# A change to a kernel

A Trainium2 kernel in raw Bass. Each change is traced through the code before it is run; then its result is given, and at the end why.

## The inputs

From the reference program:

~~~python
D_MODEL = 1024
BATCH = 1
SEQ = 256
DEPTH = 2
N_MEM = 256
RMS_EPS = 1e-6
N_SUBNORMS = 6
ML_HEADS = 4
ML_QK_DIM = D_MODEL // 2 // ML_HEADS
ML_V_DIM = D_MODEL // ML_HEADS
ML_CHUNK = 64
ML_GATE_CAP = 15.0
ML_IN_WIDTH = 2 * ML_HEADS * ML_QK_DIM + 2 * D_MODEL + 2 * ML_HEADS
SB_HEADS = 16
SB_HEAD_DIM = D_MODEL // SB_HEADS
SB_BLOCK = 128
XA_HEADS = 4
XA_HEAD_DIM = D_MODEL // XA_HEADS
D_FF = -(-8 * D_MODEL // (3 * 256)) * 256
N_ML_LAYERS = (DEPTH + 1) // 2
N_SB_LAYERS = DEPTH // 2
DEPTH_2 = 1
CHUNK = 64
Q_BLOCK = 128
EPS = 1e-6
HG_HEADS = 4
HG_DK = 128
HG_DV = 128
HG_WIDTH = HG_HEADS * HG_DK
FOX_HEADS = 8
FOX_DH = 64
FOX_WIDTH = FOX_HEADS * FOX_DH
MEM_HEADS = 4
MEM_DH = 128
MEM_WIDTH = MEM_HEADS * MEM_DH
N_BRANCH = 3
D_FF_2 = 2816
CONV_W = 3
IN_SPLITS = (HG_WIDTH, HG_WIDTH, HG_WIDTH, HG_WIDTH,
             FOX_WIDTH, FOX_WIDTH, FOX_WIDTH, FOX_HEADS,
             MEM_WIDTH, N_BRANCH * D_MODEL)
_drawn_inputs = setup_inputs
def setup_inputs(seed=0):
    out = dict(first_inputs(seed))
    for name, value in second_inputs(seed + 1).items():
        if name != "x":
            out[name + "_2"] = value
    return out
def setup_inputs(seed=0):
    import zlib
    import numpy as np
    out = dict(_drawn_inputs(seed))
    spreads = {}
    factors = {'ml_head_gain': 2.983,
     'mem_2': 2.677,
     'norm_mix_g_2': 8.0,
     'norm_mem_g_2': 8.0,
     'hgrn_lb_logits_2': 8.0,
     'hgrn_norm_g_2': 8.0,
     'fox_f_bias_2': 8.0,
     'fox_q_norm_g_2': 8.0,
     'fox_k_norm_g_2': 8.0,
     'mem_q_norm_g_2': 8.0,
     'mem_k_norm_g_2': 8.0,
     'norm_ffn_g_2': 8.0,
     'ffn_conv_b_2': 27.442}
    for name, (base, spread) in spreads.items():
        noise = np.random.default_rng([zlib.crc32(name.encode()), seed]).standard_normal(out[name].shape)
        drawn = base * np.exp(spread * noise) if base else spread * noise
        out[name] = __import__('jax').numpy.asarray(drawn.astype(out[name].dtype))
    for name, factor in factors.items():
        out[name] = (out[name] * factor).astype(out[name].dtype)
    return out
~~~

## The kernel

This version passes the check below. Parts that the changes do not touch are left out, as marked.

~~~python
from contextlib import ExitStack
import concourse.bass as bass
from concourse import mybir
ALU = mybir.AluOpType
ACT = mybir.ActivationFunctionType
AX = mybir.AxisListType
F32 = mybir.dt.float32
BF16 = mybir.dt.bfloat16
F32R = mybir.dt.float32r
U8 = mybir.dt.uint8
EPS = 1e-6
BIG = -1.0e30
# ... lines 13 to 17 left out
NRAW = 3
NSP = 4
NAMES = """
K_act K_dve V_act V_dve act_step constants dve_step f_act f_cols f_conv f_first f_gate f_hi f_lo f_prod
f_tap2 f_up fb_in fx_e fx_m fx_p fx_pa fx_pd fx_s fx_t fx_v g1_in g2_in g3_in gains gains_T gate gb_in h_A
h_A01m h_cp h_d h_e h_f h_m1 h_m2 h_n h_o h_q h_r h_sq h_z half_sq heads_T heads_a heads_d heads_n hg_act
# ... lines 24 to 35 stand in the diff
        ("lb_e", 1)),
        "m2_act": (("mk_act", 1), ("mv_act", 1), ("h_ln", 1), ("hi_act", 1), ("fq_act", 1), ("fk_act", 1), ("h_A01",
        1), ("f_ln", 1), ("fv_act", 1), ("mq_act", 1)),
        "m2_dve": (("mk_dve", 1), ("mv_dve", 1), ("h_k", 1), ("h_G", 1), ("hi_dve", 1), ("fq_dve", 1), ("fk_dve", 1),
# ... lines 40 to 47 left out
        self.n, self.of, self.raw, self.hi, self.lo = n, of, raw, hi, lo
class Chunk:
    def __init__(self, n, src, view, pieces, tm_no, cut):
        self.n, self.src, self.view, self.pieces, self.tm_no, self.cut = n, src, view, pieces, tm_no, cut
        self.end = pieces[-1].n + 1
class Rows:
    def __init__(self, h, l, sem, need):
        self.h, self.l, self.sem, self.need, self.met = h, l, sem, need, 0
# ... lines 56 to 60 left out
def build_program(nc, I, out):
    ctx = ExitStack()
    with ctx:
        def sb(name, shape, dt=F32):
            return ctx.enter_context(nc.sbuf_tensor(name, shape, dt))
        ps = ctx.enter_context(nc.psum_tensor("ps", [128, 8, 512], F32))
# ... lines 67 to 71 left out
        RR = sb("RR", [128, 11264], F32R)
        Kx = sb("Kx", [128, 8, 256])
        Vx = sb("Vx", [128, NT, D])
        grow = sb("grow", [128, 4, D])
        ident = sb("ident", [128, 128])
        identb = sb("identb", [128, 128], BF16)
# ... lines 78 to 85 stand in the diff
        gcol = sb("gcol", [128, 240])
        mhalf = sb("mhalf", [128, 8])
        st = sb("st", [128, 592])
        gb = sb("gb", [128, 4])
        fcr = sb("fcr", [8, 256])
        ar = sb("ar", [128, 13056])
        def reg(off, n):
            return ar[:, off:off + n]
# ... lines 94 to 111 left out
        def two(x):
            return x.rearrange("p (a c) -> p a c", a=2)
# ... lines 114 to 123 left out
        C = {}
        order = []
        pieces = []
        def chunk(name, src, cut):
            n = len(order)
            cols, kt = src.shape[1], src.shape[0] // 128
            view = raw[:, n % NRAW, 0:kt * cols].rearrange("p (k c) -> p k c", c=cols)
            if kt * cols <= 1024:
                views = [view]
            elif cut == "c":
                views = [view[:, :, 0:cols // 2], view[:, :, cols // 2:cols]]
            else:
                views = [view[:, 0:kt // 2, :], view[:, kt // 2:kt, :]]
            mine = []
            for v in views:
                p, k, c = len(pieces), v.shape[1], v.shape[2]
                mine.append(Piece(p, n, v, whi[:, p % NSP, 0:k * c].rearrange("p (k c) -> p k c", c=c),
                                  wlo[:, p % NSP, 0:k * c].rearrange("p (k c) -> p k c", c=c)))
                pieces.append(mine[-1])
            C[name] = Chunk(n, src, view, mine, sum(x.cut == "k" for x in order) + 1, cut)
            order.append(C[name])
# ... lines 145 to 165 left out
        W = I["ml_w_in"][0]
# ... lines 167 to 185 left out
        ffn_block(0, I["ffn_w_gate_up"][0], I["ffn_w_down"][0])
        values_chunk(1, 0, "a")
        values_chunk(1, 0, "b")
        W = I["sb_w_qkv"][0]
# ... lines 190 to 199 stand in the diff
        values_chunk(1, 1, "b")
        fm_block("xq1_", I["xa_w_q"][1], 0, 4)
        out_block("xo1_", I["xa_w_o"][1])
        tm_block("mk", I["mem_kv_w_2"][0], 0)
        ffn_block(1, I["ffn_w_gate_up"][1], I["ffn_w_down"][1])
        tm_block("mv", I["mem_kv_w_2"][0], 512)
        W = I["w_in_2"][0]
# ... lines 207 to 220 left out
        def end(name):
            return C[name].end
        S = {}
        for name in NAMES.split():
            S[name] = ctx.enter_context(nc.semaphore(name))
        before = {}
# ... lines 227 to 231 left out
        def at(name, n):
            return S[name], before.get(name, 0) + n
# ... lines 234 to 254 left out
        PT_of = [[reg(b + 1536 + 512 * i, 512).rearrange("p (m t) -> p m t", m=2) for i in range(2)] for b in (1536, 1536, 5120)]
        f_tmp = [reg(512 * i, 512) for i in range(2)]
        f_prod = [reg(1024 + 512 * i, 512) for i in range(2)]
        f_sum = [reg(2048 + 512 * i, 512) for i in range(2)]
        qT = reg(0, 2048).rearrange("p (k t) -> p k t", k=8)
        kT = reg(2048, 2048).rearrange("p (k t) -> p k t", k=8)
# ... lines 261 to 266 stand in the diff
        mv = Vx[:, 1, :].rearrange("p (t d) -> p t d", t=2)
        hq, hf, hk, hG = (reg(1024 * i, 1024).rearrange("p (h t) -> p h t", h=4) for i in range(4))
        KQ = [reg(4096, 1024), reg(1024, 1024)]
        Am = reg(5120, 1024).rearrange("p (g t) -> p g t", g=8)
        A01 = reg(6144, 512).rearrange("p (h t) -> p h t", h=4)
        hi = reg(6656, 1024).rearrange("p (t d) -> p t d", t=2)
# ... lines 273 to 291 left out
            return x.rearrange("p (b h l) -> p b h l", h=2, l=L)[:, :, 1, :]
        def early(x, L):
            return x.rearrange("p (b h l) -> p b h l", h=2, l=L)[:, :, 0, :]
        def half_bank(k, banks):
# ... lines 296 to 315 stand in the diff
                    if X.met <= k:
                        pe.wait_ge(X.sem, X.need[k])
                        X.met = k + 1
                    for part in ("hi", "lo") if k == 0 else ("lo", "hi"):
                        if part == "hi":
                            m = pe.matmul(two(ps[:, bank, :]), p.hi[:, k, :], XT2[:, k, :, :], start=k == 0, stop=k == 7)
                        else:
                            pe.matmul(ps[:, bank, 0:256], p.lo[:, k, :], X.h[:, k, :], start=False, stop=False)
                m.then_inc(S["w_used"], 1)
            def tm(name, X, k0, K, banks, second=None):
                for t in range(NT):
                    if t and second:
# ... lines 328 to 350 stand in the diff
                for j in range(n):
                    o, c = ps[0:m, bank, 256 * j:256 * j + 256], slice(m * j, m * j + m)
                    for k in range(8):
                        pe.matmul(o, p.hi[:, k, c], X.h[:, k, :], start=k == 0, stop=False)
                        pe.matmul(o, p.hi[:, k, c], X.l[:, k, :], start=False, stop=False)
                        t = pe.matmul(o, p.lo[:, k, c], X.h[:, k, :], start=False, stop=k == 7)
                t.then_inc(S["w_used"], 1)
            def turn(src, nk, sem, need, banks, done, own=False):
                for t in range(NT):
                    pe.wait_ge(*at(sem, need[t]))
# ... lines 361 to 371 left out
            def keys(l, j, bank, M):
                fm(f"K{l}_{j}", M, bank)
            def values(l, j, half, M, banks=(6, 7)):
                tm(f"V{l}_{j}{half}", M, 4 * (half == "b"), 8, banks)
            def out_chunk(name, i, X, second=None):
                tm(f"{name}{i}", X, 4 * (i // 2), 8, (i % 2, 2 + i % 2), second)
# ... lines 378 to 511 left out
            for h in (1, 2, 3, 0):
# ... lines 513 to 519 left out
                sel = selr[:, h:h + 1].to_broadcast([128, 128])
                pe.matmul(ps[:, b, 0:256], sel, lg, start=False, stop=False, skip_group_check=True)
                pe.matmul(ps[:, b, 256:384], sel, lg[:, 128:256], start=False, stop=True,
                          skip_group_check=True).then_inc(S["ml_log"], 1)
# ... lines 524 to 545 left out
            M = Rows(memTh, memTl, S["m_lo"], [k + 1 for k in range(8)])
            pe.wait_ge(S["m_lo"], 8)
            pe.wait_ge(*at("v_ones", 1))
# ... lines 549 to 562 left out
            pe.wait_ge(S["K_act"], 1)
# ... lines 564 to 572 left out
            pe.wait_ge(S["V_dve"], 1)
            pe.wait_ge(S["V_act"], 1)
# ... lines 575 to 584 left out
            pe.wait_ge(S["K_act"], 3)
            feed_forward(0, X)
            values(1, 0, "a", M)
            tm_tile("V1_0b", M, 4, 8, 6, 0)
            X = norm_rows(3)
            tm_tile("V1_0b", M, 4, 8, 7, 1)
            sb_O = Rows(Tiles([Hr[i // 2][:, i % 2, :] for i in range(6)] + [XTh[:, 6, :], XTh[:, 7, :]]),
# ... lines 592 to 686 stand in the diff
            tm_tile("V1_1b", M, 4, 8, 6, 0)
            X = norm_rows(4)
            tm_tile("V1_1b", M, 4, 8, 7, 1)
            def mem2_half(part):
                if part == 0:
                    pe.wait_ge(S["V_dve"], 4)
                    pe.wait_ge(S["V_act"], 4)
# ... lines 694 to 708 left out
            pe.wait_ge(X.sem, X.need[2])
# ... lines 710 to 713 left out
            def level(j, i):
                n = 128 if i == 7 else 64
                b0 = 4 + 2 * (j % 2)
                if i == 7:
                    pe.wait_ge(*at("h_k", 1))
                    pe.wait_ge(S["h_q"], 2)
                    pair = [(k8[:, g, :], q8[:, g, :]) for g in range(8)]
                else:
# ... lines 722 to 729 left out
                    pair = [(g, late(g, 1 << i)) for g in g8]
# ... lines 731 to 791 left out
            def fox_pair(g, j):
                n = 2 * g + j
                both = [(ps[:, 4 + 2 * j + i, :], slice(64 * i, 64 * i + 64)) for i in range(2)]
                for i, (o, r) in enumerate(both):
                    sel = selr[:, 2 * n + i:2 * n + i + 1].to_broadcast([128, 128])
# ... lines 797 to 812 left out
            def fox_values(g):
                pe.wait_ge(S["fx_pa"], 2 * g + 2)
                pe.wait_ge(S["fx_pd"], 2 * g + 2)
                for h4 in range(4):
                    h, c = 4 * g + h4, 256 * (h4 // 2)
                    o = ps[64 * (h % 2):64 * (h % 2) + 64, 4, :]
                    pe.matmul(o[:, c:c + 256], fv[:, 0, 64 * h:64 * h + 64], PTf[:, h4, 0:256], start=True, stop=False,
                              skip_group_check=True)
# ... lines 821 to 913 left out
        def scalar_program(act):
            made = [0]
            own = [0]
            def hi_to(n):
                while made[0] < min(n, len(pieces)):
                    p = pieces[made[0]]
                    if p.n == 0:
                        act.wait_ge(S["w_first"], 16)
                    elif p.n == 1 or pieces[p.n - 1].of != p.of:
                        act.wait_ge(S[f"w_raw{p.of % NRAW}"], 16 * (p.of // NRAW + 1))
                    if p.n >= NSP:
                        act.wait_ge(S["w_used"], p.n - NSP + 1)
                    act.activation(p.hi, p.raw, ACT.Copy).then_inc(S["w_hi"], 1)
                    made[0] += 1
            def past(name):
                hi_to(end(name) + NSP)
            def step(i):
                own[0] += 1
                i.then_inc(S["act_step"], 1)
                return own[0]
# ... lines 934 to 944 left out
            def norm_hi(no, g):
                for k in range(8):
# ... lines 947 to 950 left out
                    act.activation(XTh[:, k, :], ps[:, b, 256 * half:256 * half + 256], ACT.Copy,
                                   scale=g[:, k:k + 1]).then_inc(S["n_hi"], 1)
            def mem_hi(i, part, g):
                for k in range(4):
# ... lines 955 to 958 left out
                    act.activation(memTh[:, 4 * part + k, :], ps[:, b, 256 * half:256 * half + 256], ACT.Copy,
                                   scale=g[:, 4 * part + k:4 * part + k + 1]).then_inc(S["m_hi"], 1)
            def post_squares(i, first, second):
                for t in range(NT):
                    sem, v = (first, second)[t]
# ... lines 964 to 966 left out
            def evac(dst, name, bank, sem, t=1):
                act.wait_ge(*((S["w_used"], end(name)) if t else (S["tm_first"], C[name].tm_no)))
                act.activation(dst, ps[:, bank, :], ACT.Copy).then_inc(S[sem], 1)
# ... lines 970 to 973 left out
            def exps(l, h, scale):
                act.wait_ge(S["xm"], 4 * l + h + 1)
                nm, ns, sm, ri = xa_st[l][h]
                for t in range(NT):
                    e = act.activation(P_of[l][h % 3][:, t, :], ps[:, 4 + h % 2, 256 * t:256 * t + 256], ACT.Exp,
                                       bias=ns[:, t:t + 1], scale=scale, accum_out=sm[:, t:t + 1])
# ... lines 980 to 1002 left out
            def feed_forward(f):
                def hidden(j):
# ... lines 1005 to 1010 left out
                    for i in range(2):
                        k = 2 * j + i
                        c = act.activation(two(tmp)[:, i, :], two(f_sum[j % 2])[:, i, :], ACT.Identity,
                                           scale=taps(2, k), bias=taps(3, k))
# ... lines 1015 to 1094 left out
            act.wait_ge(S["w_used"], end("K0_1"))
            act.activation(Kx[:, 2:4, :], two(ps[:, 1, :]), ACT.Copy).then_inc(S["K_act"], 1)
# ... lines 1097 to 1099 left out
            for k in range(8):
# ... lines 1101 to 1104 left out
                act.activation(XTh[:, k, :], ps[:, b, 256 * half:256 * half + 256], ACT.Copy,
                               scale=g[:, k:k + 1]).then_inc(S["z_hi"], 1)
# ... lines 1107 to 1113 left out
            act.wait_ge(S["w_used"], end("K0_3"))
            act.activation(Kx[:, 6:8, :], two(ps[:, 5, :]), ACT.Copy).then_inc(S["K_act"], 1)
# ... lines 1116 to 1125 left out
            act.wait_ge(S["w_used"], end("K1_1"))
            act.activation(Kx[:, 2:4, :], two(ps[:, 5, :]), ACT.Copy).then_inc(S["K_act"], 1)
# ... lines 1128 to 1135 left out
            evac(Vx[:, 1, 0:512], "V1_0b", 7, "V_act")
            past("V1_0b")
            def sb_q(c):
                past(f"sbq{c}")
# ... lines 1140 to 1185 stand in the diff
            squares(4)
            past("V1_1a")
            mem_squares(1)
            norm_hi(4, gain1(1, 2))
            evac(Vx[:, 1, 512:1024], "V1_1b", 7, "V_act")
# ... lines 1191 to 1207 left out
            for i in range(2):
                past(f"hq{i}")
                act.wait_ge(S["w_used"], end(f"hq{i}"))
                act.activation(hq[:, 2 * i:2 * i + 2, :], two(ps[:, i, :]), ACT.Silu).then_inc(S["h_q"], 1)
            for i in range(2):
                past(f"hf{i}")
                act.wait_ge(S["w_used"], end(f"hf{i}"))
                act.activation(hf[:, 2 * i:2 * i + 2, :], two(ps[:, 2 + i, :]), ACT.Sigmoid).then_inc(S["h_f"], 1)
            act.wait_ge(*at("h_k", 1))
            act.activation(hf, hf, ACT.Ln).then_inc(S["h_ln"], 1)
            def decayed(i):
                kq = KQ[i % 2]
                act.wait_ge(S["h_d"], i + 1)
                act.activation(early(kq, 1 << i), early(kq, 1 << i), ACT.Exp, scale=-1.0).then_inc(S["h_e"], 1)
                act.activation(late(kq, 1 << i), late(kq, 1 << i), ACT.Exp).then_inc(S["h_e"], 1)
# ... lines 1223 to 1227 left out
            def turned(dst, bank, half, sem, need, done, **scale):
                act.wait_ge(*at(sem, need))
                act.activation(dst, ps[:, bank, 256 * half:256 * half + 256], ACT.Copy, **scale).then_inc(S[done], 1)
# ... lines 1231 to 1362 left out
        def vector_program(dve):
            made = [0]
            own = [0]
            def lo_to(n):
                while made[0] < min(n, len(pieces)):
                    p = pieces[made[0]]
                    if p.n == 2:
                        dve.wait_ge(S["lo_first"], 1)
                    if p.n != 1:
                        dve.wait_ge(S["w_hi"], p.n + 1)
                        dve.tensor_tensor(p.lo, p.raw, p.hi.bitcast(F32), ALU.subtract).then_inc(S["w_lo"], 2 if p.n == 2 else 1)
                    made[0] += 1
            def past(name):
                lo_to(end(name) + NSP)
            def step(i):
                own[0] += 1
                i.then_inc(S["dve_step"], 1)
                return own[0]
# ... lines 1381 to 1415 left out
            def pair(dst, name, bank, sem):
                dve.wait_ge(S["w_used"], end(name))
                dve.tensor_copy(dst, two(ps[:, bank, :])).then_inc(S[sem], 1)
            def first_tile(dst, name, bank, sem):
                dve.wait_ge(S["tm_first"], C[name].tm_no)
                dve.tensor_copy(dst, ps[:, bank, :]).then_inc(S[sem], 1)
# ... lines 1422 to 1425 left out
                dve.wait_ge(S["dve_step"], step(dve.tensor_reduce(nm, two(ps[:, 4 + h % 2, :]), AX.X, ALU.max, negate=True)))
# ... lines 1427 to 1460 left out
                            dve.wait_ge(S["dve_step"], step(dve.scalar_tensor_tensor(
                                tmp[:, i, 1:256], a4[:, i, 0:255], taps(1, k), tmp[:, i, 1:256], ALU.mult, ALU.add)))
# ... lines 1463 to 1491 left out
            dve.wait_ge(S["dve_step"], step(dve.tensor_tensor_scan(spc, onesf[0:4, :], fg, 0.0, ALU.mult, ALU.add)))
            dve.scalar_tensor_tensor(av, ig, 15.0, spc, ALU.mult, ALU.add).then_inc(S["ml_a"], 1)
            dve.wait_ge(*at("ml_a", 1))
            dve.wait_ge(S["dve_step"], step(dve.tensor_tensor_scan(mv_, av, av, 0.0, ALU.max, ALU.max)))
            dve.tensor_tensor(dv, spc, mv_, ALU.subtract).then_inc(S["ml_d"], 1)
            dve.wait_ge(*at("sel", 2))
            dve.wait_ge(S["dve_step"], step(dve.tensor_scalar(lg[0:4, :], mv_, -1.0, None, ALU.mult)))
# ... lines 1499 to 1524 left out
            dve.wait_ge(S["dve_step"], step(dve.tensor_tensor(lb_mx, l0, l1, ALU.max)))
# ... lines 1526 to 1528 left out
            dve.wait_ge(S["dve_step"], step(dve.tensor_tensor(lb_sum, lb_e[:, 0:4], lb_e[:, 4:8], ALU.add)))
            dve.wait_ge(S["dve_step"], step(dve.reciprocal(lb_sum, lb_sum)))
            dve.wait_ge(S["dve_step"], step(dve.tensor_tensor(lb, lb_e[:, 0:4], lb_sum, ALU.mult)))
# ... lines 1532 to 1534 left out
            for t in range(NT):
# ... lines 1536 to 1538 left out
                dve.wait_ge(S["dve_step"], step(dve.tensor_copy(dn, ps[:, 4:8, 256:257].rearrange("p h o -> p (h o)"))))
                dve.wait_ge(*at("ml_em", 1))
                dve.wait_ge(S["dve_step"], step(dve.scalar_tensor_tensor(dm, dn, -1.0, emc[:, 8 * t + 4:8 * t + 8],
                                                                         ALU.mult, ALU.max)))
                dve.wait_ge(S["dve_step"], step(dve.tensor_tensor(dn, dn, dm, ALU.max)))
                dve.wait_ge(S["dve_step"], step(dve.reciprocal(rd, dn)))
# ... lines 1545 to 1552 left out
                if not t:
                    past("K0_0")
                    dve.wait_ge(*at("levels", 1))
# ... lines 1556 to 1588 left out
            past("V1_0a")
            first_tile(Vx[:, 0, 0:512], "V1_0b", 6, "V_dve")
            norm_lo(3, gain1(1, 0))
# ... lines 1592 to 1629 stand in the diff
            normed(4)
            gain_columns(2)
            past("V1_1a")
            norm_lo(4, gain1(1, 2))
            first_tile(Vx[:, 0, 512:1024], "V1_1b", 6, "V_dve")
# ... lines 1635 to 1653 left out
            dve.wait_ge(S["dve_step"], bounds)
# ... lines 1655 to 1657 left out
            dve.wait_ge(S["dve_step"], step(f))
            dve.tensor_scalar(hk, hf, -1.0, 1.0, ALU.mult, ALU.add).then_inc(S["h_k"], 1)
# ... lines 1660 to 1666 left out
            def decayed(i):
# ... lines 1668 to 1672 left out
                dve.tensor_tensor(kq.rearrange("p (b c) -> p b c", c=2 * L), gr,
                                  gr[:, :, L - 1:L].to_broadcast([128, 512 // L, 2 * L]), ALU.subtract).then_inc(S["h_d"], 1)
                dve.wait_ge(S["h_e"], 2 * i + 1)
                dve.tensor_tensor(early(kq, L), early(kq, L), early(kflat, L), ALU.mult).then_inc(S["h_m1"], 1)
            def kept(j, i):
                b = 4 + 2 * (j % 2)
                dve.wait_ge(S["h_A"], j + 1)
                if j == 0:
                    dve.wait_ge(*at("am0", 1))
                    dve.wait_ge(*at("levels", 1))
# ... lines 1683 to 1749 left out
            dve.wait_ge(S["dve_step"], step(dve.scalar_tensor_tensor(fl, fl, 0.0, fc, ALU.min, ALU.subtract)))
# ... lines 1751 to 1753 left out
            dve.wait_ge(S["dve_step"], step(dve.tensor_scalar(lg[0:8, :], fc, -1.0, None, ALU.mult)))
# ... lines 1755 to 1792 left out
                    dve.wait_ge(S["dve_step"], step(dve.tensor_reduce(m, ps[:, 4:8, cols[t]], AX.X, ALU.max)))
                    dve.wait_ge(S["dve_step"], step(dve.tensor_tensor(m, m, fcol, ALU.add)))
# ... lines 1795 to 1876 left out
            for t in range(NT):
                for half in range(2):
                    c = slice(512 * half, 512 * half + 512)
                    dve.wait_ge(S["f_first"], 3 + 2 * t + half)
                    dve.tensor_tensor(xr[:, t, c], xr[:, t, c], ps[:, 2 * t + half, :], ALU.add).then_inc(S["resid"], 1)
        def gpsimd_program(pool):
            own = [0]
            def step(i):
                own[0] += 1
                i.then_inc(S["pool_step"], 1)
                return own[0]
            def rstd(stat3, n, cnt, sem, need, done):
                ss, m, r = stat3
                pool.wait_ge(*at(sem, need))
                pool.wait_ge(S["pool_step"], step(pool.tensor_scalar(m, ss, 1.0 / cnt, EPS, ALU.mult, ALU.add)))
                pool.tensor_tensor(r, m, mhalf[:, 0:n], ALU.pow).then_inc(S[done], 1)
# ... lines 1893 to 1910 left out
            pool.memset(mhalf[:, :], -0.5).then_inc(S["mhalf"], 1)
            pool.wait_ge(S["pool_step"], z)
            pool.affine_select(ident[:, :], ident[:, :], [[-1, 128]], ALU.not_equal, 1.0, base=0,
                               channel_multiplier=1).then_inc(S["ident"], 1)
            pool.wait_ge(*at("mhalf", 1))
# ... lines 1916 to 1918 left out
            pool.tensor_tensor(second.lo, second.raw, second.hi.bitcast(F32), ALU.subtract).then_inc(S["lo_first"], 1)
            pool.affine_select(identb[:, :], identb[:, :], [[-1, 128]], ALU.not_equal, 1.0, base=0,
                               channel_multiplier=1).then_inc(S["identb"], 1)
            pool.memset(lg.bitcast(F32), 0.0).then_inc(S["sel"], 1)
            pool.tensor_tensor(selr[:, :], ident[:, 0:8], ident[:, 32:40], ALU.add).then_inc(S["sel"], 1)
            for m, cm, st_, base in ((mInc, -1, 1, 0), (mStr, -1, 1, -1), (mRow, 1, -1, 0)):
# ... lines 1925 to 1936 stand in the diff
            for i in range(7):
                L = 1 << i
                v = late(lf[:, i, :], L)
                pool.wait_ge(S["pool_step"], step(pool.memset(v, 1.0)))
                pool.wait_ge(S["pool_step"], step(pool.affine_select(
# ... lines 1942 to 1945 left out
            pool.tensor_copy(lvl[:, :, :], lf).then_inc(S["levels"], 1)
# ... lines 1947 to 1964 left out
            pool.memset(V4[:, :, :, 256:257], 1.0).then_inc(S["v_ones"], 1)
# ... lines 1966 to 1987 left out
            pool.wait_ge(S["w_used"], end("hq0"))
# ... lines 1989 to 2017 left out
        def sync_program(sp):
            for t in range(NT):
                sp.dma_start(xr[:, t, :], x2[:, t, :]).then_inc(S[f"x_in{t}"], 16)
            for c in order:
                if c.n >= NRAW:
                    sp.wait_ge(S["w_lo"], order[c.n - NRAW].end)
                src, sem = c.src.rearrange("(k p) c -> p k c", p=128), S[f"w_raw{c.n % NRAW}"]
# ... lines 2025 to 2073 left out
~~~

## The check

Each version is built for the chip and then run in the instruction-level simulator with its race detector on. The run must end, and the outputs must be finite and agree with the reference within bounds. A version can fail by a data race, a semaphore race, a deadlock, NaN or inf, wrong values, a read of memory that it has not written, or a refusal by the build. The simulator fills memory that was never written with NaN and refuses most reads of bytes that still belong to an earlier tile. The race detector takes semaphore waits and drains, with what follows from them, as order. Queue order serves between TensorE's matmuls and transposes, except in the row-tile case below; on another engine it does not order a compute instruction's write after an earlier compute instruction's read, whatever the distance. It also counts as data races, when nothing orders them, two engines on one PSUM bank and 32-partition quadrant, reads included; two matmuls from different row tiles of one tiling mode into one bank and quadrant; and two Pool instructions in which different Q7 cores both read or both write the same 16 partitions, the cores being counted from each operand's start partition. A wait on an engine's compute instruction covers its earlier compute instructions. Most reads of SBUF or PSUM bytes last written under another tensor's name are refused, padding included.

## Change 1, to the kernel above

~~~diff
--- before.py
+++ after.py
@@ -24,12 +24,12 @@
 hn_r hn_sq hn_ss ho_r ho_sq ho_ss lg_zero lo_first m2_act m2_dve mT_T mT_hi mT_lo m_T m_hi m_lo m_r m_sq m_x
 mem0_in0 mem0_in1 mem1_in0 mem1_in1 mg mg0 ml_act ml_cols ml_dec ml_dve ml_hs ml_log ml_num ml_og ml_p ml_qk
 ml_z mlv_act mlv_dve mo_add mt n_T n_hi n_lo n_r n_sq n_x out pa_m pa_r pa_sq pool_step resid row_in0 row_in1
-row_in2 row_in3 row_in4 row_in5 sb_a sb_hi sb_k sb_ln sb_lo sb_q sb_sp sb_v sb_w sb_z sbv_act sbv_dve
+row_in2 row_in3 row_in4 row_in5 sb_a sb_c sb_hi sb_k sb_ln sb_lo sb_q sb_t sb_v sb_w sb_z sbv_act sbv_dve
 tm_first w_first w_hi w_lo w_raw0 w_raw1 w_raw2 w_used x_in0 x_in1 xe xm xo xo_hi xp xq xs xt xv xw ya_hi
 ya_lo yb_hi yb_lo z_T z_hi z_lo
 """
 SHARED = {
-        "constants": (("mhalf", 1), ("ident", 1), ("identb", 1), ("sel", 2), ("masks", 3), ("ones", 3), ("levels", 1), ("v_ones",
+        "constants": (("mhalf", 1), ("ident", 1), ("identb", 1), ("sel", 2), ("masks", 3), ("ones", 2), ("levels", 1), ("v_ones",
         1), ("am0", 1)),
         "ml_act": (("mlq1", 1), ("ml_ig", 1), ("ml_fg", 1), ("ml_lf", 1), ("mlk1", 1), ("ml_em", 1), ("lb_exp", 1)),
         "ml_dve": (("mlq0", 1), ("ml_b15", 1), ("ml_a", 1), ("ml_d", 1), ("ml_ng", 1), ("mlk0", 1), ("ml_acol", 1),
@@ -78,8 +78,6 @@
         mInc = sb("mInc", [128, 128], BF16)
         mStr = sb("mStr", [128, 128], BF16)
         mRow = sb("mRow", [128, 128], BF16)
-        triN = sb("triN", [128, 128])
-        onesN = sb("onesN", [128, 128])
         selr = sb("selr", [128, 8], F32R)
         lvl = sb("lvl", [128, 8, 128], U8)
         onesf = sb("onesf", [128, 256])
@@ -190,10 +188,9 @@
         for name, c in (("sbq0", 0), ("sbk0", 1024), ("sbq1", 256), ("sbk1", 1280)):
             chunk(name, W[:, c:c + 256], "c")
         tm_block("sbv0", W, 2048)
-        for name, c in (("sbq2", 512), ("sbk2", 1536), ("sbq3", 768)):
+        for name, c in (("sbq2", 512), ("sbk2", 1536), ("sbq3", 768), ("sbk3", 1792)):
             chunk(name, W[:, c:c + 256], "c")
         tm_block("sbv1", W, 2560)
-        chunk("sbk3", W[:, 1792:2048], "c")
         keys_chunk(1, 3)
         out_block("sbo", I["sb_w_out"][0])
         values_chunk(1, 1, "a")
@@ -261,6 +258,7 @@
         Vs = reg(4096, 2048).rearrange("p (t d) -> p t d", t=2)
         Sp = [reg(6144 + 768 * i, 768).rearrange("p (h c) -> p h c", h=2) for i in range(3)]
         Aw = [reg(8448 + 768 * i, 768).rearrange("p (h c) -> p h c", h=2) for i in range(2)]
+        within = reg(12672, 384)
         Oh2 = [r[:, 0:2, :] for r in Hr] + [XTh[:, 6:8, :]]
         Ol2 = [r[:, 2:4, :] for r in Hr] + [XTl[:, 6:8, :]]
         mk = Vx[:, 0, :].rearrange("p (t d) -> p t d", t=2)
@@ -296,20 +294,23 @@
             return banks[k // 4 * 2 + k % 2], k % 4 // 2
         def tensor_program(pe):
             def fm(name, X, bank):
-                for i, p in enumerate(C[name].pieces):
-                    o = ps[:, bank, 256 * i:256 * i + 256]
-                    if p.n == 1:
-                        pe.wait_ge(S["lo_first"], 1)
-                    else:
-                        pe.wait_ge(S["w_lo"], p.n + 1)
-                    for k in range(8):
-                        if X.met <= k:
-                            pe.wait_ge(X.sem, X.need[k])
-                            X.met = k + 1
-                        pe.matmul(o, p.hi[:, k, :], X.h[:, k, :], start=k == 0, stop=False)
-                        pe.matmul(o, p.hi[:, k, :], X.l[:, k, :], start=False, stop=False)
-                        m = pe.matmul(o, p.lo[:, k, :], X.h[:, k, :], start=False, stop=k == 7)
-                    m.then_inc(S["w_used"], 1)
+                for i in range(2):
+                    fm_piece(name, X, bank, i)
+            def fm_piece(name, X, bank, i):
+                p = C[name].pieces[i]
+                o = ps[:, bank, 256 * i:256 * i + 256]
+                if p.n == 1:
+                    pe.wait_ge(S["lo_first"], 1)
+                else:
+                    pe.wait_ge(S["w_lo"], p.n + 1)
+                for k in range(8):
+                    if X.met <= k:
+                        pe.wait_ge(X.sem, X.need[k])
+                        X.met = k + 1
+                    pe.matmul(o, p.hi[:, k, :], X.h[:, k, :], start=k == 0, stop=False)
+                    pe.matmul(o, p.hi[:, k, :], X.l[:, k, :], start=False, stop=False)
+                    m = pe.matmul(o, p.lo[:, k, :], X.h[:, k, :], start=False, stop=k == 7)
+                m.then_inc(S["w_used"], 1)
             def wide(p, X, bank):
                 pe.wait_ge(S["w_lo"], p.n + 1)
                 for k in range(8):
@@ -328,23 +329,26 @@
                         pe.wait_ge(*at(*second))
                     tm_tile(name, X, k0, K, banks[t], t)
             def tm_tile(name, X, k0, K, bank, t):
-                o = ps[:, bank, :]
-                r = slice(128 * t, 128 * t + 128)
-                for i, p in enumerate(C[name].pieces):
-                    if not t:
-                        pe.wait_ge(S["w_lo"], p.n + 1)
-                    for k in range(2):
-                        g = k0 + 2 * i + k
-                        if X.met <= g:
-                            pe.wait_ge(X.sem, X.need[g])
-                            X.met = g + 1
-                        pe.matmul(o, X.h[:, g, r], p.hi[:, k, :], start=g == 0, stop=False)
-                        pe.matmul(o, X.h[:, g, r], p.lo[:, k, :], start=False, stop=False)
-                        m = pe.matmul(o, X.l[:, g, r], p.hi[:, k, :], start=False, stop=g == K - 1)
+                for i in range(2):
+                    m = tm_piece(name, X, k0, K, bank, t, i)
                     if t:
                         m.then_inc(S["w_used"], 1)
                 if not t:
                     m.then_inc(S["tm_first"], 1)
+            def tm_piece(name, X, k0, K, bank, t, i):
+                o, p = ps[:, bank, :], C[name].pieces[i]
+                r = slice(128 * t, 128 * t + 128)
+                if not t:
+                    pe.wait_ge(S["w_lo"], p.n + 1)
+                for k in range(2):
+                    g = k0 + 2 * i + k
+                    if X.met <= g:
+                        pe.wait_ge(X.sem, X.need[g])
+                        X.met = g + 1
+                    pe.matmul(o, X.h[:, g, r], p.hi[:, k, :], start=g == 0, stop=False)
+                    pe.matmul(o, X.h[:, g, r], p.lo[:, k, :], start=False, stop=False)
+                    m = pe.matmul(o, X.l[:, g, r], p.hi[:, k, :], start=False, stop=g == K - 1)
+                return m
             def gate_rows(name, X, bank, m, n):
                 p, = C[name].pieces
                 pe.wait_ge(S["w_lo"], p.n + 1)
@@ -592,95 +596,106 @@
                         Tiles([Hr[i // 2][:, 2 + i % 2, :] for i in range(6)] + [XTl[:, 6, :], XTl[:, 7, :]]),
                         S["sb_lo"], [k // 2 + 1 for k in range(8)])
             def sb_scores(p):
+                if p >= 2:
+                    pe.wait_ge(S["sb_c"], p - 1)
+                if p % 2 == 0:
+                    pe.wait_ge(S["sb_q"], p // 2 + 1)
+                    pe.wait_ge(S["sb_k"], p // 2 + 1)
                 both = [(ps[:, 4 + 2 * (p % 2) + h, :], slice(64 * h, 64 * h + 64)) for h in range(2)]
                 for o, r in both:
-                    pe.matmul(o[:, 0:128], identb[:, :], mStr[:, :], start=True, stop=False, skip_group_check=True)
-                    pe.matmul(o[:, 256:384], identb[:, :], mStr[:, :], start=False, stop=False, skip_group_check=True)
+                    pe.matmul(o[:, 0:128], mStr[:, :], identb[:, :], start=True, stop=False, skip_group_check=True)
+                    pe.matmul(o[:, 256:384], mStr[:, :], identb[:, :], start=False, stop=False, skip_group_check=True)
                 for o, r in both:
-                    m = pe.matmul(o[:, 0:256], kT[r, p, 0:128], qT[r, p, :], start=False, stop=False, skip_group_check=True)
+                    m = pe.matmul(o[:, 128:384], qT[r, p, 128:256], kT[r, p, :], start=False, stop=False, skip_group_check=True)
                 m.then_inc(S["sb_z"], 1)
                 for o, r in both:
-                    m = pe.matmul(o[:, 256:384], kT[r, p, 128:256], qT[r, p, 128:256], start=False, stop=False,
-                                  skip_group_check=True)
+                    m = pe.matmul(o[:, 0:128], qT[r, p, 0:128], kT[r, p, 0:128], start=False, stop=True, skip_group_check=True)
                     m.then_inc(S["sb_z"], 1)
-            def sb_weights(p):
-                pe.wait_ge(S["sb_sp"], p + 1)
+            def sb_turn(p):
+                pe.wait_ge(S["sb_a"], p + 1)
                 for h in range(2):
-                    o = ps[:, 4 + 2 * (p % 2) + h, :]
-                    s = Sp[p % 3][:, h, :]
-                    pe.matmul(o[:, 0:256], triN[:, :], s[:, 0:256], start=False, stop=False, skip_group_check=True)
-                    pe.matmul(o[:, 128:256], onesN[:, :], s[:, 256:384], start=False, stop=False, skip_group_check=True)
-                    m = pe.matmul(o[:, 256:384], triN[:, :], s[:, 256:384], start=False, stop=True, skip_group_check=True)
-                m.then_inc(S["sb_w"], 1)
+                    for j in range(3):
+                        c = slice(128 * j, 128 * j + 128)
+                        m = pe.transpose(ps[:, 4 + 2 * (p % 2) + h, c], Sp[p % 3][:, h, c], ident[:, :])
+                m.then_inc(S["sb_t"], 1)
             def sb_values(p):
                 c = 256 * (p % 2)
-                pe.wait_ge(S["sb_a"], p + 1)
+                pe.wait_ge(S["sb_c"], p + 1)
+                if p % 4 == 0:
+                    pe.wait_ge(S["sbv_dve"], p // 4 + 1)
+                    pe.wait_ge(S["sbv_act"], p // 4 + 1)
+                if p in (2, 4):
+                    pe.wait_ge(S["sb_lo"], p // 2)
                 for h in range(2):
-                    o = ps[64 * h:64 * h + 64, 3, :]
+                    o = ps[64 * h:64 * h + 64, 3 if p < 6 else 4, :]
                     d = 128 * p + 64 * h
                     pe.matmul(o[:, c:c + 256], Vs[:, 0, d:d + 64], Aw[p % 2][:, h, 0:256], start=True, stop=False,
                               skip_group_check=True)
                     m = pe.matmul(o[:, c + 128:c + 256], Vs[:, 1, d:d + 64], Aw[p % 2][:, h, 256:384], start=False,
                                   stop=True, skip_group_check=True)
                 m.then_inc(S["sb_v"], 1)
-            for i in range(10):
-                if i == 0:
-                    pe.wait_ge(X.sem, X.need[2])
-                    fm("sbq0", X, 0)
-                    fm("sbk0", X, 1)
-                    fm("sbq1", X, 2)
-                    pe.wait_ge(S["V_dve"], 3)
-                    pe.wait_ge(S["V_act"], 3)
-                    pe.wait_ge(*at("ones", 3))
-                if i == 1:
-                    fm("sbk1", X, 0)
-                    tm("sbv0a", X, 0, 8, (1, 2), ("sb_q", 2))
-                    tm("sbv0b", X, 4, 8, (1, 2))
-                if i == 2:
-                    pe.wait_ge(S["sb_k"], 2)
-                    fm("sbq2", X, 0)
-                if i == 3:
-                    pe.wait_ge(S["sbv_dve"], 1)
-                    fm("sbk2", X, 1)
-                    pe.wait_ge(S["sbv_act"], 1)
-                    fm("sbq3", X, 2)
-                if i == 4:
-                    pe.wait_ge(S["sb_q"], 3)
-                    tm("sbv1a", X, 0, 8, (0, 1), ("sb_k", 3))
-                    tm("sbv1b", X, 4, 8, (0, 1))
-                if i == 5:
-                    pe.wait_ge(S["sb_q"], 4)
-                    fm("sbk3", X, 2)
-                if i == 6:
-                    pe.wait_ge(S["sbv_act"], 2)
-                    keys(1, 3, 1, M)
-                if i == 7:
-                    pe.wait_ge(S["sbv_dve"], 2)
-                    out_chunk("sbo", 0, sb_O, ("sb_k", 4))
-                if i < 8:
-                    if i >= 2:
-                        pe.wait_ge(S["sb_a"], i - 1)
-                    if i % 2 == 0:
-                        pe.wait_ge(S["sb_q"], i // 2 + 1)
-                        pe.wait_ge(S["sb_k"], i // 2 + 1)
-                    sb_scores(i)
-                if i == 8:
-                    pe.wait_ge(S["K_act"], 4)
-                    tm_tile("sbo1", sb_O, 0, 8, 1, 0)
-                if 1 <= i < 9:
-                    sb_weights(i - 1)
-                if i >= 2:
-                    p = i - 2
-                    if p % 4 == 0:
-                        pe.wait_ge(S["sbv_dve"], p // 4 + 1)
-                        pe.wait_ge(S["sbv_act"], p // 4 + 1)
-                    if p >= 2 and p % 2 == 0:
-                        pe.wait_ge(S["sb_lo"], p // 2)
-                    sb_values(p)
-            pe.wait_ge(S["sb_lo"], 4)
+            pe.wait_ge(X.sem, X.need[2])
+            fm("sbq0", X, 0)
+            fm("sbk0", X, 1)
+            fm("sbq1", X, 2)
+            pe.wait_ge(S["V_dve"], 3)
+            pe.wait_ge(S["V_act"], 3)
+            sb_scores(0)
+            fm("sbk1", X, 0)
+            tm_tile("sbv0a", X, 0, 8, 1, 0)
+            sb_scores(1)
+            tm_tile("sbv0a", X, 0, 8, 2, 1)
+            tm_tile("sbv0b", X, 4, 8, 1, 0)
+            sb_turn(0)
+            tm_tile("sbv0b", X, 4, 8, 2, 1)
+            sb_scores(2)
+            fm("sbq2", X, 0)
+            sb_turn(1)
+            sb_values(0)
+            fm_piece("sbk2", X, 1, 0)
+            sb_scores(3)
+            fm_piece("sbk2", X, 1, 1)
+            fm_piece("sbq3", X, 2, 0)
+            sb_turn(2)
+            sb_values(1)
+            fm_piece("sbq3", X, 2, 1)
+            sb_scores(4)
+            pe.wait_ge(S["sb_q"], 3)
+            fm("sbk3", X, 0)
+            sb_turn(3)
+            sb_values(2)
+            tm_tile("sbv1a", X, 0, 8, 1, 0)
+            sb_scores(5)
+            pe.wait_ge(S["sb_q"], 4)
+            tm_tile("sbv1a", X, 0, 8, 2, 1)
+            tm_tile("sbv1b", X, 4, 8, 1, 0)
+            sb_turn(4)
+            sb_values(3)
+            tm_tile("sbv1b", X, 4, 8, 2, 1)
+            sb_scores(6)
+            keys(1, 3, 0, M)
+            sb_turn(5)
+            sb_values(4)
+            sb_scores(7)
+            pe.wait_ge(S["K_act"], 4)
+            tm_tile("sbo0", sb_O, 0, 8, 0, 0)
+            sb_turn(6)
+            tm_tile("sbo0", sb_O, 0, 8, 2, 1)
+            sb_values(5)
+            tm_tile("sbo1", sb_O, 0, 8, 1, 0)
+            sb_values(6)
+            pe.wait_ge(S["sb_lo"], 3)
             tm_tile("sbo1", sb_O, 0, 8, 3, 1)
-            out_chunk("sbo", 2, sb_O)
-            out_chunk("sbo", 3, sb_O)
+            sb_turn(7)
+            tm_piece("sbo2", sb_O, 4, 8, 0, 0, 0)
+            tm_piece("sbo2", sb_O, 4, 8, 2, 1, 0).then_inc(S["w_used"], 1)
+            sb_values(7)
+            tm_piece("sbo3", sb_O, 4, 8, 1, 0, 0)
+            tm_piece("sbo3", sb_O, 4, 8, 3, 1, 0)
+            tm_piece("sbo2", sb_O, 4, 8, 0, 0, 1).then_inc(S["tm_first"], 1)
+            tm_piece("sbo2", sb_O, 4, 8, 2, 1, 1).then_inc(S["w_used"], 2)
+            tm_piece("sbo3", sb_O, 4, 8, 1, 0, 1).then_inc(S["tm_first"], 1)
+            tm_piece("sbo3", sb_O, 4, 8, 3, 1, 1).then_inc(S["w_used"], 1)
             pe.wait_ge(S["g3_in"], 32)
             pe.transpose(ps[:, 4, 0:88], grows[0:88, 2, :], ident[0:88, 0:88]).then_inc(S["gains_T"], 1)
             values(1, 1, "a", M)
@@ -1140,46 +1155,59 @@
                 act.wait_ge(S["w_used"], end(f"sbq{c}"))
                 act.activation(qT[:, 2 * c:2 * c + 2, :], two(ps[:, (0, 2, 0, 2)[c], :]), ACT.Copy,
                                scale=0.125).then_inc(S["sb_q"], 1)
-            for i in range(10):
-                if i == 0:
-                    sb_q(0)
-                    past("sbk0")
-                    sb_q(1)
-                if i == 1:
-                    past("sbk1")
-                    past("sbv0b")
-                    evac(Vs[:, 1, 0:512], "sbv0b", 2, "sbv_act")
-                if i == 2:
-                    sb_q(2)
-                if i == 3:
-                    past("sbk2")
-                    sb_q(3)
-                if i == 4:
-                    past("sbv1b")
-                    evac(Vs[:, 1, 512:1024], "sbv1b", 1, "sbv_act")
-                if i == 5:
-                    past("sbk3")
-                if i == 6:
-                    past("K1_3")
-                    act.wait_ge(S["w_used"], end("K1_3"))
-                    act.activation(Kx[:, 6:8, :], two(ps[:, 1, :]), ACT.Copy).then_inc(S["K_act"], 1)
-                if i == 7:
-                    past("sbo0")
-                if i < 8:
-                    b, s = 4 + 2 * (i % 2), Sp[i % 3]
-                    act.wait_ge(S["sb_z"], 3 * i + 3)
-                    act.wait_ge(S["act_step"], step(act.activation(s, ps[:, b:b + 2, 0:384], ACT.Abs)))
-                    act.wait_ge(S["act_step"], step(act.activation(s, s, ACT.Exp, scale=-1.0)))
-                    act.activation(s, s, ACT.Ln, bias=1.0).then_inc(S["sb_ln"], 1)
-                if 1 <= i < 9:
-                    p = i - 1
-                    b = 4 + 2 * (p % 2)
-                    act.wait_ge(S["sb_w"], i)
-                    act.activation(Aw[p % 2], ps[:, b:b + 2, 0:384], ACT.Exp).then_inc(S["sb_a"], 1)
-                if i >= 2 and i % 2:
-                    p = i - 2
-                    act.wait_ge(S["sb_v"], p + 1)
-                    act.activation(Oh2[p // 2], two(ps[:, 3, :]), ACT.Copy).then_inc(S["sb_hi"], 1)
+            def sb_logs(p):
+                b, s = 4 + 2 * (p % 2), Sp[p % 3]
+                act.wait_ge(S["sb_z"], 3 * p + 3)
+                act.wait_ge(S["act_step"], step(act.activation(s, ps[:, b:b + 2, 0:384], ACT.Abs)))
+                act.wait_ge(S["act_step"], step(act.activation(s, s, ACT.Exp, scale=-1.0)))
+                act.activation(s, s, ACT.Ln, bias=1.0).then_inc(S["sb_ln"], 1)
+            def sb_exps(p):
+                act.wait_ge(S["sb_w"], p + 1)
+                act.activation(Sp[p % 3], Sp[p % 3], ACT.Exp).then_inc(S["sb_a"], 1)
+            def sb_out(n):
+                act.wait_ge(S["sb_v"], 2 * n + 2)
+                act.activation(Oh2[n], two(ps[:, 3 if n < 3 else 4, :]), ACT.Copy).then_inc(S["sb_hi"], 1)
+            sb_q(0)
+            past("sbk0")
+            sb_q(1)
+            sb_logs(0)
+            past("sbk1")
+            sb_exps(0)
+            sb_logs(1)
+            past("sbv0b")
+            evac(Vs[:, 1, 0:512], "sbv0b", 2, "sbv_act")
+            sb_exps(1)
+            sb_logs(2)
+            sb_q(2)
+            hi_to(end("sbk2") - 1 + NSP)
+            sb_exps(2)
+            sb_logs(3)
+            past("sbk2")
+            hi_to(end("sbq3") - 1 + NSP)
+            sb_out(0)
+            sb_q(3)
+            sb_exps(3)
+            sb_logs(4)
+            past("sbk3")
+            sb_exps(4)
+            sb_logs(5)
+            past("sbv1a")
+            sb_out(1)
+            past("sbv1b")
+            evac(Vs[:, 1, 512:1024], "sbv1b", 2, "sbv_act")
+            sb_exps(5)
+            sb_logs(6)
+            past("K1_3")
+            act.wait_ge(S["w_used"], end("K1_3"))
+            act.activation(Kx[:, 6:8, :], two(ps[:, 0, :]), ACT.Copy).then_inc(S["K_act"], 1)
+            sb_exps(6)
+            sb_logs(7)
+            past("sbo0")
+            sb_out(2)
+            sb_exps(7)
+            past("sbo1")
+            hi_to(end("sbo2") - 1 + NSP)
+            sb_out(3)
             past("sbo2")
             post_squares(3, ("tm_first", C["sbo3"].tm_no), ("w_used", end("sbo3")))
             past("sbo3")
@@ -1592,38 +1620,65 @@
             past("V1_0b")
             def sb_k(c):
                 past(f"sbk{c}")
-                pair(kT[:, 2 * c:2 * c + 2, :], f"sbk{c}", (1, 0, 1, 2)[c], "sb_k")
-            for i in range(10):
-                if i == 0:
-                    past("sbq0")
-                    sb_k(0)
-                    past("sbq1")
-                if i == 1:
-                    sb_k(1)
-                    past("sbv0b")
-                    first_tile(Vs[:, 0, 0:512], "sbv0b", 1, "sbv_dve")
-                if i == 2:
-                    past("sbq2")
-                if i == 3:
-                    sb_k(2)
-                    past("sbq3")
-                if i == 4:
-                    past("sbv1b")
-                    first_tile(Vs[:, 0, 512:1024], "sbv1b", 0, "sbv_dve")
-                if i == 5:
-                    sb_k(3)
-                if i == 6:
-                    past("K1_3")
-                if i == 7:
-                    past("sbo0")
-                if i < 8:
-                    b, s = 4 + 2 * (i % 2), Sp[i % 3]
-                    dve.wait_ge(S["sb_ln"], i + 1)
-                    dve.scalar_tensor_tensor(s, ps[:, b:b + 2, 0:384], 0.0, s, ALU.max, ALU.add).then_inc(S["sb_sp"], 1)
-                if i >= 2 and i % 2:
-                    p = (i - 2) // 2
-                    dve.wait_ge(S["sb_hi"], p + 1)
-                    dve.tensor_tensor(Ol2[p], two(ps[:, 3, :]), Oh2[p].bitcast(F32), ALU.subtract).then_inc(S["sb_lo"], 1)
+                pair(kT[:, 2 * c:2 * c + 2, :], f"sbk{c}", (1, 0, 1, 0)[c], "sb_k")
+            def sb_sums(p):
+                b, s = 4 + 2 * (p % 2), Sp[p % 3]
+                dve.wait_ge(S["sb_ln"], p + 1)
+                dve.wait_ge(S["dve_step"], step(dve.scalar_tensor_tensor(s, ps[:, b:b + 2, 0:384], 0.0, s, ALU.max, ALU.add)))
+                for h in range(2):
+                    z = step(dve.tensor_tensor_scan(s[:, h, ::-1], within, s[:, h, ::-1], 0.0, ALU.mult, ALU.add))
+                dve.wait_ge(S["dve_step"], z)
+                dve.tensor_tensor(s, ps[:, b:b + 2, 0:384], s, ALU.subtract).then_inc(S["sb_w"], 1)
+            def sb_turned(p):
+                b = 4 + 2 * (p % 2)
+                dve.wait_ge(S["sb_t"], p + 1)
+                dve.tensor_copy(Aw[p % 2], ps[:, b:b + 2, 0:384]).then_inc(S["sb_c"], 1)
+            def sb_rest(n):
+                dve.wait_ge(S["sb_hi"], n + 1)
+                dve.tensor_tensor(Ol2[n], two(ps[:, 3 if n < 3 else 4, :]), Oh2[n].bitcast(F32), ALU.subtract).then_inc(S["sb_lo"], 1)
+            past("sbq0")
+            sb_k(0)
+            past("sbq1")
+            dve.wait_ge(*at("ones", 2))
+            sb_sums(0)
+            sb_k(1)
+            past("sbv0a")
+            sb_sums(1)
+            sb_turned(0)
+            first_tile(Vs[:, 0, 0:512], "sbv0b", 1, "sbv_dve")
+            past("sbv0b")
+            lo_to(end("sbq2") - 1 + NSP)
+            sb_sums(2)
+            past("sbq2")
+            sb_turned(1)
+            sb_k(2)
+            sb_sums(3)
+            lo_to(end("sbq3") - 1 + NSP)
+            sb_turned(2)
+            sb_rest(0)
+            past("sbq3")
+            lo_to(end("sbk3") - 1 + NSP)
+            sb_sums(4)
+            sb_k(3)
+            sb_turned(3)
+            past("sbv1a")
+            sb_sums(5)
+            sb_turned(4)
+            first_tile(Vs[:, 0, 512:1024], "sbv1b", 1, "sbv_dve")
+            sb_rest(1)
+            past("sbv1b")
+            lo_to(end("K1_3") - 1 + NSP)
+            sb_sums(6)
+            past("K1_3")
+            sb_turned(5)
+            sb_turned(6)
+            sb_sums(7)
+            past("sbo0")
+            sb_rest(2)
+            sb_turned(7)
+            past("sbo1")
+            lo_to(end("sbo2") - 1 + NSP)
+            sb_rest(3)
             past("sbo2")
             post_add(3)
             past("sbo3")
@@ -1925,12 +1980,10 @@
                 pool.wait_ge(S["pool_step"], step(pool.memset(m[:, :], 0.0)))
                 pool.affine_select(m[:, :], m[:, :], [[st_, 128]], ALU.is_ge, BIG, base=base,
                                    channel_multiplier=cm).then_inc(S["masks"], 1)
-            z = step(pool.memset(triN[:, :], -1.0))
+            z = step(pool.memset(within, 1.0))
             pool.memset(onesf[:, :], 1.0).then_inc(S["ones"], 1)
-            pool.memset(onesN[:, :], -1.0).then_inc(S["ones"], 1)
             pool.wait_ge(S["pool_step"], z)
-            pool.affine_select(triN[:, :], triN[:, :], [[-1, 128]], ALU.is_ge, 0.0, base=0,
-                               channel_multiplier=1).then_inc(S["ones"], 1)
+            pool.memset(within.rearrange("p (a c) -> p a c", c=128)[:, ::2, 0:1], 0.0).then_inc(S["ones"], 1)
             lf = Kx[:, 0:4, :].rearrange("p a (i t) -> p (a i) t", t=128)
             z = step(pool.memset(lf, 0.0))
             pool.wait_ge(S["pool_step"], z)
~~~

### Trace

1. The diff, in order.
   - NAMES: `sb_sp` is dropped; `sb_c` and `sb_t` are added. SHARED "constants" takes `ones` as 2.
   - SBUF: `triN` and `onesN` go. `within = reg(12672, 384)` is added.
   - Chunk order: `sbk3` moves ahead of `sbv1`.
   - `fm` is split into `fm_piece`, and `tm_tile` into `tm_piece`.
   - TensorE: scores are laid out [query, key] in banks 4 to 7. `sb_turn` transposes `Sp` back into those banks, and `sb_values` uses bank 3, or bank 4 for p of 6 and 7. The ten-trip loop becomes a written-out schedule over banks 0 to 3.
   - ScalarE: `sb_logs`, `sb_exps`, `sb_out`. VectorE: `sb_sums` (scan), `sb_turned`, `sb_rest`.
   - Pool: `within` is filled with ones, with zeros at two columns.

2. Is the score layout consistent? `matmul(o[:, 0:128], mStr, identb)` gives mStr transposed, so [query, key], with BIG wherever key is not below query. The first `start=True` clears the bank's bits. Columns 256:384 are then overwritten by the second mask. `qT[r, p, 128:256]` against all of kT fills 128:384: 128:256 overwrites and 256:384 adds onto the mask. The last matmul adds onto 0:128. The bits behave as the Trainium skill's PSUM page states, and `sb_z` gains 3 per p, matching `3 * p + 3`.

3. Does the scan reset in the right place? Reversed index 0 is column 383. Indices 0 to 255 run over query tile 1, keys 255 down to 0, and index 256 is column 127, the start of query tile 0. `[:, ::2, 0:1]` zeroes `within` at 0 and 256. The inclusive suffix sum subtracted from the score matches what the removed triN/onesN matmuls formed. A masked element has softplus 0 and a weight of exp(BIG) = 0, so no NaN arises. `within` ends at 13056, exactly the width of `ar`. Its other users in `ar` are in lines left out; `Aw[1]` ends at 9984.

4. Are banks 4 to 7 and `Sp`/`Aw` ordered? For p=0: Abs reads banks 4 and 5, DVE reads them until `sb_w` 1, ACT's exp gives `sb_a` 1, and PE transposes only after that. `sb_turned(0)` waits `sb_t` 1 and gives `sb_c` 1, on which `sb_scores(2)` waits. For `Aw`: `sb_values(0)` precedes `sb_turn(2)` on PE, so `sb_t` 3 covers that read. The same holds for values(4) before turn(6) and values(5) before turn(7). `Sp[0]` is rewritten for p=3 after `sb_z` 12, which follows `sb_turn(0)`. These all close. Values 6 enter bank 4 only after `sb_c` 7.

5. Banks 0 to 3 need a bank-by-bank walk, because the removed loop carried its waits in its branches. Among those waits were `("sb_q", 2)` on the second tile of sbv0a, `sb_k` 2, `sbv_dve` 1, `sbv_act` 1, `sb_q` 3, `("sb_k", 3)`, `sb_q` 4, `sbv_act` 2, `sbv_dve` 2, `("sb_k", 4)`, `K_act` 4 and `sb_lo`.
   - sbk1 into bank 0: sbq0's evacuation is `sb_q` 1, waited in `sb_scores(0)`.
   - sbv0a tile 0 into bank 1: sbk0's copy is `sb_k` 1, also waited there.
   - sbq2 into bank 0: `sb_k` 2 in `sb_scores(2)`.
   - sbk2 into bank 1 and sbq3 into bank 2: `sbv_dve` 1 and `sbv_act` 1 in `sb_values(0)`.
   - sbk3 into bank 0: printed `sb_q` 3.
   - sbv1a into bank 1: `sb_k` 3 in `sb_scores(4)`. Into bank 2: printed `sb_q` 4.
   - K1_3 into bank 0: `sb_k` 4 in `sb_scores(6)`.
   - sbo0 into bank 0: `K_act` 4. sbo0 and sbo1 into banks 2 and 1: `sb_values(4)` waits both sbv semaphores at 2. sbo1 into bank 3: `sb_lo` 3.
   
   One entry of the list remains: sbv0a tile 1 into bank 2.

6. What orders `tm_tile("sbv0a", X, 0, 8, 2, 1)` after the reader of sbq1? `fm("sbq1", X, 2)` left sbq1 in bank 2, and ACT reads it in `sb_q(1)` from `two(ps[:, (0, 2, 0, 2)[c], :])`, incrementing `sb_q` to 2. After that fm, PE waits for `V_dve` 3, `V_act` 3, then in `sb_scores(0)` for `sb_q` 1 and `sb_k` 1, then for `w_lo` in sbk1 and sbv0a tile 0. `sb_scores(1)` is odd and below 2, so it waits on nothing. Tile 1 itself has no `w_lo` wait (`if not t`), and X was met long before.

7. Could a `w_lo` wait carry the order indirectly? Number the pieces from end("V1_0b") = 0: sbq0 0,1; sbk0 2,3; sbq1 4,5; sbk1 6,7; sbv0a 8,9. The strongest PE wait is `w_lo` 10, for piece 9. DVE produces it in `past("sbq1")`, which runs to 6 + 4 = 10, after `w_hi` 10. ACT makes that hi inside `sb_q(1)`, in its first line `past("sbq1")`, ahead of the wait on `w_used` and ahead of the activation that reads bank 2. A wait covers earlier instructions only, so the read is not included. `sb_k` 1 comes from DVE earlier still, and `V_act` 3 precedes the sbq evacuations. No path remains.

8. The race can be real as well as formal: sbq1's evacuation waits for `w_used` 6, and PE meanwhile runs scores(0), sbk1, one tile and scores(1). Usually the read finishes in time, but nothing forces it. The write `start=g == 0` covers partitions 0 to 127 of bank 2, exactly what ACT reads. The PSUM page says two engines on one bank and quadrant must be semaphore-guarded.

9. Remaining places. In the sbo2/sbo3 interleave, sbo2 is pieces 30,31 and sbo3 32,33. PE needs lo of 32 before 31 is used; hi of 33 needs `w_used` 30, which sbo1's end supplies, and `past("sbo1")` emits through 33. The `w_used` increments 1, 2, 1 total four, and sbo3's first piece is finished before the 2. `hi_to(end("sbo2") - 1 + NSP)` needs `w_used` 31, given before PE waits on `sb_lo` 4. No cycle appears there. The transposes are fp32 into fp32 PSUM with an fp32 identity.

10. Weighing: the arithmetic and the new transpose path hold, and no deadlock was found. The dropped `("sb_q", 2)` leaves ACT's read of bank 2 and PE's sbv0a tile 1 write unordered on every schedule. A race report at that bank is forecast.

Verdict before the run: it fails with a data race (chance of passing: 5 in 100).

### Result

The version failed with a data race.

~~~text
PsumBankConflict: PSUM bank conflict (core 0): PE WRITE(ps) and the earlier Activation READ(ps) both use PSUM bank 2, partitions 0-31, and nothing orders them: the earlier instruction is Activation instruction #295 and engine PE is only synchronized with Activation instructions through #294.
Prior Instruction I-1166 : ACT Activation wait:S[w_used]>=147 out=[dt.float32@ar_set+512:[[13056, 128], [1, 512]]] in=[dt.float32@ps_set+1024:[[4096, 128], [1, 512]], 0, 0.125, 0] func=ActivationFunctionType.Copy  update:S[sb_q]++1
Current Instruction I-7866 :  PE Matmult out=[dt.float32@ps_set+1024:[[4096, 128], [1, 512]]] in=[dt.float32r@whi_set+1024:[[4096, 128], [1, 512]], dt.float32r@RR_set+128:[[11264, 128], [1, 128]]] start_tensor_calc=True stop_tensor_calc=False tile_size=(128, 128) tile_position=(0, 0) 
~~~

## Trying a fix

Steps 5 to 8 found it: PE's Matmult I-7866 (sbv0a tile 1) writes bank 2, unordered after Activation #295, I-1166, the sbq1 read that raises sb_q; PE is synchronized only through #294. The repair supplies sb_q 2 before that tile.

~~~diff
--- before.py
+++ after.py
@@ -645,4 +645,5 @@
             tm_tile("sbv0a", X, 0, 8, 1, 0)
             sb_scores(1)
+            pe.wait_ge(S["sb_q"], 2)
             tm_tile("sbv0a", X, 0, 8, 2, 1)
             tm_tile("sbv0b", X, 4, 8, 1, 0)
~~~

The second sb_q increment completes with the bank 2 read, so the tile's first write follows it. ScalarE reaches that read after sbq1 alone: its piece 9 needs w_used 6, already given, and sb_logs(0) comes later, so the wait closes no cycle. Step 5's other banks have their waits. The main remaining risk is a hidden second fault, likeliest around within at 12672, whose neighbours in ar stand in left-out lines. Chance of passing: 85 in 100.

The patched version passed the check.

The pass confirms that the wait for `sb_q` 2 cures the fault and that it hid no second one; the patched version was not run on a chip. The write now follows the bank's previous reader. Given up is the overlap of that read with this tile and the TensorE work queued behind it; the rest of the new schedule stands.

## Why change 1 failed

Before the change, `tm("sbv0a", X, 0, 8, (1, 2), ("sb_q", 2))` carried the wait between its two tiles; splitting the call dropped it. The rule comes from the check and the Trainium skill's PSUM page: two engines on one bank and quadrant need a semaphore between them, because the hardware does not arbitrate. On a chip a late read could also take sbv0a sums as queries; how often is not run.

The trace in hindsight. The forecast was right, and by the real cause. Step 5 decided it by listing waits of the removed loop that guard banks 0 to 3 and finding no replacement for `("sb_q", 2)`. Steps 6 and 7 ruled out an indirect order, and the message's "through #294", one short of the read at #295, agrees with step 7.

Step 3 left other users of the `within` columns open, since those lines are left out. Step 8's "Usually the read finishes in time" is a guess, not run.

The patched version's pass settles, for the simulator, the doubts about `within`, the scan, the transposes and the sbo2/sbo3 interleave, none of which the repair changes.

To carry over. When a call or loop that carried waits is split up or written out, check for each PSUM bank that some order still covers the previous reader. A wait on another product of the reader's engine helps only if that product was issued after the read.
